# A change to a kernel

A Trainium2 kernel in Tile. Each change is traced through the code before it is run; then its result is given, and at the end why.

## The inputs

From the reference program:

~~~python
D_MODEL = 1024
BATCH = 1
SEQ = 512
DEPTH = 1
HEAD_DIM = 64
POOL_WINDOWS = (2, 4, 8, 16)
POOL_WIDTH = D_MODEL // 4
POOL_GROUP = POOL_WIDTH // len(POOL_WINDOWS)
RWKV_WIDTH = 3 * D_MODEL // 8
RWKV_HEADS = RWKV_WIDTH // HEAD_DIM
DECAY_LORA = 64
ICLR_LORA = 64
GATE_LORA = 128
VRES_LORA = 32
RWKV_GN_EPS = 64e-5
RWKV_COLS = 3 * RWKV_WIDTH + DECAY_LORA + ICLR_LORA + GATE_LORA
MLSTM_WIDTH = D_MODEL - POOL_WIDTH - RWKV_WIDTH
MLSTM_HEADS = MLSTM_WIDTH // HEAD_DIM
MLSTM_CONV = 4
MLSTM_CHUNK = 64
MLSTM_COLS = 4 * MLSTM_WIDTH + 2 * MLSTM_HEADS
D_MIX = POOL_WIDTH + RWKV_WIDTH + MLSTM_WIDTH
D_IN = POOL_WIDTH + RWKV_COLS + MLSTM_COLS
N_EXPERTS = 32
TOP_K = 4
D_FF = D_MODEL
SWIGLU_LIMIT = 7.0
SWIGLU_ALPHA = 1.702
MOE_BLOCK = 256
LN_EPS = 1e-5
DEEPNORM_ALPHA = (2 * DEPTH) ** 0.25
DEEPNORM_BETA = (8 * DEPTH) ** -0.25
kernel_name = 'hybrid_pool_rwkv7_mlstm_moe_deepnorm'
F32 = jnp.float32
~~~

The reference program's inputs, by name, type and shape:

~~~text
x: float32 [1, 512, 1024]
w_in: float32 [1, 1024, 3212]
pool_w: float32 [1, 4, 64, 64]
pool_scale: float32 [1, 256]
rwkv_mu: float32 [1, 1408]
rwkv_w0: float32 [1, 384]
rwkv_w2: float32 [1, 64, 384]
rwkv_a0: float32 [1, 384]
rwkv_a2: float32 [1, 64, 384]
rwkv_g2: float32 [1, 128, 384]
rwkv_kk_scale: float32 [1, 384]
rwkv_ka: float32 [1, 384]
rwkv_rk: float32 [1, 6, 64]
rwkv_lnx_g: float32 [1, 384]
rwkv_lnx_b: float32 [1, 384]
rwkv_v0: float32 [0, 384]
rwkv_v1: float32 [0, 1024, 32]
rwkv_v2: float32 [0, 32, 384]
mlstm_conv_w: float32 [1, 4, 768]
mlstm_conv_b: float32 [1, 768]
mlstm_b_i: float32 [1, 6]
mlstm_b_f: float32 [1, 6]
mlstm_norm_g: float32 [1, 384]
w_out: float32 [1, 1024, 1024]
ln1_g: float32 [1, 1024]
ln1_b: float32 [1, 1024]
router_w: float32 [1, 1024, 32]
router_b: float32 [1, 32]
w_gate_up: float32 [1, 32, 1024, 2048]
b_gate_up: float32 [1, 32, 2048]
w_down: float32 [1, 32, 1024, 1024]
b_down: float32 [1, 32, 1024]
ln2_g: float32 [1, 1024]
ln2_b: float32 [1, 1024]
~~~

## The kernel

This version passes the check below. Parts that the changes do not touch are left out, as marked.

~~~python
import math
from contextlib import ExitStack
import numpy as np
import concourse.bass as bass
import concourse.tile as tile
from concourse import mybir
import concourse._compat as _compat
def _warn_once_fixed(msg, *args, **kwargs):
    kwargs.pop("level", None)
_compat.warn_once_per_call_stack = _warn_once_fixed
_compat.log.warn_once_per_call_stack = _warn_once_fixed
try:
    bass.log.warn_once_per_call_stack = _warn_once_fixed
except Exception:
    pass
F32 = mybir.dt.float32
F32R = mybir.dt.float32r
BF = mybir.dt.bfloat16
I32 = mybir.dt.int32
U32 = mybir.dt.uint32
AF = mybir.ActivationFunctionType
OP = mybir.AluOpType
AX = mybir.AxisListType
PSUM = bass.MemoryType.PSUM
DRAM = bass.MemoryType.DRAM
T, D, NT, NK = 512, 1024, 4, 8
NE, FF = 32, 1024
KAPPA = math.exp(-0.5)
ALPHA = 2.0 ** 0.25
CAP = 96
OB = 104
PADROWS = 128
CONST_W = {}
def _consts():
    P = np.arange(128)
    cols = {}
    cols["ident"] = np.eye(128)
    strict = (P[:, None] < P[None, :]).astype(np.float64)
    incl = (P[:, None] <= P[None, :]).astype(np.float64)
    cols["mask2"] = np.concatenate([strict, incl], 1)
    cols["mneg"] = np.where(incl > 0, 0.0, -1e30)
    cols["bd1"] = (P[:, None] // 64 == P[None, :] // 64).astype(np.float64)
    sel = np.zeros((128, 3, 128))
    for j in range(3):
        for q in range(128):
            sel[2 * j + q // 64, j, q] = 1.0
    cols["sel"] = sel.reshape(128, 384)
    rc = np.zeros((128, 2, 16))
    rp = np.zeros((128, 2))
    for j in range(2):
        for h in range(2):
            w = (2, 4, 8, 16)[2 * j + h]
            rc[64 * h:64 * h + 64, j, :] = 1.0 / np.minimum(np.arange(16) + 1, w)
            rp[64 * h:64 * h + 64, j] = 1.0 / w
    cols["rc"] = rc.reshape(128, 32)
    cols["rp"] = rp
    cols["iota32"] = np.tile(np.arange(32)[None], (128, 1))
    cols["iota96"] = np.tile(np.arange(CAP)[None], (128, 1))
    cols["tok"] = P[:, None] + 128 * np.arange(4)[None] - T
    cols["pad"] = T + P[:, None]
    cols["cq"] = np.stack([P // 64, P // 32], 1)
    cols["bsel0"] = P[:, None] % 64 - P[None, :] // 64
    cols["bsel2"] = P[:, None] - P[None, :] // 32
    cols["bd2"] = (P[:, None] // 64 == np.arange(2)[None]).astype(np.float64)
    at, parts = {}, []
    n = 0
    for k, a in cols.items():
        at[k] = (n, a.shape[1])
        n += a.shape[1]
        parts.append(a)
    return np.concatenate(parts, 1).astype(np.float32), at
CONSTS, CAT = _consts()
PROWS = [("mu", 11), ("w0", 3), ("a0", 3), ("kks", 3), ("ka", 3), ("rk", 3),
# ... lines 74 to 78 left out
NPR = _n
SLOTS = {k: (2064 if k in "tuws" else 2048, n) for k, n in dict(x=2, y=1, z=1, r=4, l=1, m=4, b=1, t=1, u=1, w=1, s=1, c=1, q=1, k=1).items()}
WC = 536
EARLY, LATE = (0, 1, 5, 6, 7), (2, 3, 4)
RING = "rrrxxbrummmwstmyzqkc"
class Trunk:
    def __init__(self, ctx, tc, a):
        self.ctx, self.tc, self.nc, self.a = ctx, tc, tc.nc, a
    def setup(self):
        nc, tc, a = self.nc, self.tc, self.a
        self.cp = cp = self.ctx.enter_context(tc.tile_pool(name="const", bufs=1))
        self.dp = self.ctx.enter_context(tc.tile_pool(name="dram", bufs=1, space=DRAM))
        self.ident = cp.tile([128, 128], F32, name="ident")
        nc.sync.dma_start(self.ident, a["consts"][:, 0:128])
        self.C = cp.tile([128, CONSTS.shape[1] - 128], F32, name="cst")
        self.c = {k: self.C[:, o - 128:o - 128 + n] for k, (o, n) in CAT.items() if k != "ident"}
        e = cp.tile([128, 2], F32, name="eps")
        self.eps = {v: e[:, q:q + 1] for q, v in enumerate((1e-5, 64e-5))}
        for v, col in self.eps.items():
            nc.vector.memset(col, v)
        self.wd = self.dp.tile([6, T], F32, name="wd")
        self.tab = self.dp.tile([NE * 512, 2], F32, name="tab")
        self.hd = self.dp.tile([T + PADROWS, D], F32, name="hd")
        self.yd = self.dp.tile([T + PADROWS, D], F32, name="yd")
    def params(self):
        nc, a, cp = self.nc, self.a, self.sp
        prow = cp.tile([NPR, 128], F32, name="prow")
# ... lines 106 to 114 left out
        self.pc = cp.tile([128, NPR], F32, name="pcol")
        nc.vector.tensor_copy(self.pc, p[:, :NPR])
        self.omm = cp.tile([128, 11], F32, name="omm")
        nc.vector.tensor_scalar(self.omm, self.col("mu", 0, 11), -1.0, 1.0, OP.mult, OP.add)
        self.half = cp.tile([128, 9], F32, name="half")
        for i, key in enumerate(("w0", "a0", "ka")):
            nc.vector.tensor_scalar(self.half[:, 3 * i:3 * i + 3], self.col(key, 0, 3), 0.5, None, OP.mult)
    def slot(self, tag, name, dt=F32):
        n, bufs = SLOTS[tag]
        return self.gp.tile([128, n], dt, name=name, tag=tag, bufs=bufs)
    def col(self, key, j, n=1):
        return self.pc[:, PAT[key] + j:PAT[key] + j + n]
    def bank(self, tag="ps"):
        return self.ps.tile([128, 512], F32, name=tag, tag=tag, bufs=4 if tag == "ps" else 2)
    def split(self, src, hi, lo, eng=None):
        nc = self.nc
        self.hi_ins = nc.scalar.activation(hi, src, AF.Copy)
        return (eng or nc.vector).tensor_tensor(lo, src, hi, OP.subtract)
    def wtiles(self, k, n):
        return [self.wp.tile([128, WC], dt, name=nm, tag=nm, bufs=self.wbufs[nm])[:, :k * n].rearrange("p (k c) -> p k c", k=k)
                for nm, dt in (("wraw", F32), ("whi", F32R), ("wlo", F32R))]
    def bcast(self, t, src, n):
        return self.nc.scalar.dma_start(t, bass.AP(tensor=src.tensor, offset=src.offset, ap=[[0, 128], [1, n]]))
# ... lines 138 to 157 left out
    def load_w(self, c0, n, m, eng=None):
        src = self.a["w_in"].rearrange("(k p) c -> p k c", p=128)
        out = []
        for q in range(0, NK, m):
            raw, hi, lo = self.wtiles(m, n)
            self.nc.sync.dma_start(raw, src[:, q:q + m, c0:c0 + n])
            self.split(raw, hi, lo, eng)
            out += [(hi[:, k], lo[:, k]) for k in range(m)]
        return out
    def inproj_T(self, c0, eng=None):
        nc = self.nc
        w = self.load_w(c0, 128, 4, eng) if c0 != 1408 else self.w0
        p = self.bank("pi")
        for k in range(NK):
            xh, xl = self.xhi[k // 4][:, k % 4], self.xlo[k // 4][:, k % 4]
            hi, lo = w[k]
            nc.tensor.matmul(p, hi, xh, start=(k == 0), stop=False)
            nc.tensor.matmul(p, hi, xl, start=False, stop=False)
            nc.tensor.matmul(p, lo, xh, start=False, stop=(k == NK - 1))
        return p
    def ml_vo(self):
# ... lines 179 to 212 left out
        for i in range(NT):
            V = self.V1[:, i, :, 0:64]
            mean = self.sp.tile([128, 6], F32, name="vmean", bufs=2)
# ... lines 216 to 238 left out
    def ml_gates(self, gt):
        nc = self.nc
        bias = self.sp.tile([6, 2], F32, name="gbias")
        ps = []
        for q, b in enumerate(("mlstm_b_i", "mlstm_b_f")):
            b = self.a[b]
            nc.sync.dma_start(bias[:, q:q + 1], bass.AP(tensor=b.tensor, offset=b.offset, ap=[[1, 6], [1, 1]]))
            p = self.bank()
            for i in range(NT):
                nc.tensor.transpose(p[0:6, 128 * i:128 * i + 128], gt[:, i, 6 * q:6 * q + 6], self.ident)
            ps.append(p)
        ig, fg = (z[0:6, 1536:2048] for z in self.sqk)
        g, m, QT = self.wdad[0:6], self.cv[0:6, 1024:1536], self.cv[:, 1536:2048]
        ab = u = QT[0:6]
        w = fg
        v4 = lambda x: x.rearrange("p (i t) -> p i t", i=4)
        nc.gpsimd.memset(QT, 0.0)
        nc.gpsimd.memset(m, 1.0)
        nc.gpsimd.memset(v4(m)[:, :, 0:1], 0.0)
        nc.scalar.activation(ig, ps[0][0:6], AF.Identity, bias=bias[:, 0:1])
        nc.scalar.activation(fg, ps[1][0:6], AF.Identity, bias=bias[:, 1:2])
# ... lines 260 to 266 left out
        nc.vector.tensor_tensor(w, g, m, OP.subtract)
        nc.sync.dma_start(self.wd, w)
        nc.vector.tensor_tensor(v4(QT[32:38]), v4(u), v4(w)[:, :, 127:128].to_broadcast([6, 4, 128]), OP.add)
        nc.vector.tensor_copy(QT[64:70, 0:128], w[:, 0:128])
        nc.vector.tensor_tensor(v4(QT[64:70])[:, 1:4], v4(w)[:, 1:4], v4(m)[:, 0:3, 127:128].to_broadcast([6, 3, 128]), OP.add)
        nc.vector.tensor_scalar(QT[96:102], m, -1.0, None, OP.mult)
        nc.scalar.activation(QT[32:38], QT[32:38], AF.Exp)
        nc.scalar.activation(QT[64:70], QT[64:70], AF.Exp)
        nc.scalar.activation(QT[96:102], QT[96:102], AF.Exp)
        self.gate_rows = QT
        wl = self.wl = g[:, 0:4]
        nc.vector.tensor_copy(wl, v4(QT[64:70])[:, :, 127])
    def ml_decays(self):
        nc, QT = self.nc, self.gate_rows
        p = self.bank("pm")
        for j in range(3):
            nc.tensor.matmul(p[:, 4 * j:4 * j + 4], self.c["sel"][0:6, j * 128:j * 128 + 128], self.wl, start=True, stop=True)
        self.cdec = self.sp.tile([128, 3, 4], F32, name="cdec")
        nc.vector.tensor_copy(self.cdec, p[:, :12].rearrange("p (j i) -> p j i", j=3))
        p = self.bank("pm")
        for i in range(NT):
            nc.tensor.transpose(p[:, i * 128:i * 128 + 128], QT[:, i * 128:i * 128 + 128], self.ident)
        self.Q = self.sp.tile([128, 4, 4, 6], F32, name="Q")
        nc.vector.tensor_copy(self.Q, p.rearrange("p (i q r) -> p i q r", i=4, q=4)[:, :, :, 0:6])
    def ml_ready(self):
        self.ml_decays()
        nc = self.nc
        self.mlc = [self.slot(n, "mlc") for n in "cz"]
        self.Cb = [z[:, 1536:1926].rearrange("p (j v) -> p j v", j=3) for z in self.sqk]
        self.CF = self.sV1[:, 1560:1950].rearrange("p (j v) -> p j v", j=3)
        for z in self.sqk:
            nc.gpsimd.memset(z[:, 1536:1926], 0.0)
    def ml_scores(self, i):
# ... lines 300 to 303 left out
        DW = s[0][:, 0:768].rearrange("p (h t) -> p h t", h=6)
        ke = s[1].rearrange("p (h v) -> p h v", h=6)
        nc.sync.dma_start(DW, bass.AP(tensor=self.wd.tensor, offset=self.wd.offset + i * 128, ap=[[0, 128], [T, 6], [1, 128]]))
        nc.vector.tensor_tensor(DW, DW, c["mneg"].unsqueeze(1).to_broadcast([128, 6, 128]), OP.add)
        for h in range(6):
            self.exp_ins = nc.scalar.activation(DW[:, h], DW[:, h], AF.Exp, bias=self.Q[:, i, 0, h:h + 1])
# ... lines 310 to 316 left out
        if i < NT - 1:
            pk = self.bank("pi")
            for j in range(3):
                nc.tensor.transpose(pk[:, j * 128:j * 128 + 128], self.k2[j][:, t], self.ident)
            nc.vector.tensor_tensor(ke, pk[:, :384].rearrange("p (h c) -> p h c", h=6),
                                    self.Q[:, i, 1].unsqueeze(2).to_broadcast([128, 6, 64]), OP.mult)
        return s
    def ml_state(self, i, s, st):
        nc = self.nc
        t = slice(i * 128, i * 128 + 128)
        DW = s[0][:, 0:768].rearrange("p (h t) -> p h t", h=6)
# ... lines 328 to 359 left out
    def ml_out(self, i, s):
# ... lines 361 to 365 left out
        mrs = self.sp.tile([128, 4, 6], F32, name="mrs", bufs=2)
# ... lines 367 to 371 left out
        nc.vector.reduce_sum(v, y, axis=AX.X)
# ... lines 373 to 379 left out
    def rsqrt(self, y, v, eps, t):
        nc = self.nc
        i = nc.scalar.activation(y, v, AF.Sqrt, bias=self.eps[eps])
        if self.exp_ins is not None:
            self.after(i, self.exp_ins)
        nc.vector.reciprocal(y, y)
        nc.vector.scalar_tensor_tensor(t, v, eps, y, OP.add, OP.mult)
        nc.vector.scalar_tensor_tensor(t, t, -0.5, y, OP.mult, OP.mult)
        nc.vector.scalar_tensor_tensor(y, t, 1.5, y, OP.add, OP.mult)
    def head_norm(self, src, dst, eps):
        nc, sm = self.nc, self.sp
        st = sm.tile([128, 6, 6], F32, name="bst", bufs=2)
        mv = sm.tile([128, 6, 2], F32, name="bmv", bufs=2)
        rs = sm.tile([128, 4, 6], F32, name="brs", bufs=2)
        for h in range(6):
            nc.vector.bn_stats(st[:, h], src[:, h])
            nc.vector.bn_aggr(mv[:, h], st[:, h])
        self.rsqrt(rs[:, 1], mv[:, :, 1], eps, rs[:, 2])
        nc.vector.scalar_tensor_tensor(rs[:, 3], mv[:, :, 0], -1.0, rs[:, 1], OP.mult, OP.mult)
        for h in range(6):
            nc.scalar.activation(dst[:, h], src[:, h], AF.Identity, bias=rs[:, 3, h:h + 1], scale=rs[:, 1, h:h + 1])
# ... lines 401 to 432 left out
    def shift_mix(self, p, j, dst):
        nc = self.nc
        nc.scalar.activation(dst, p, AF.Copy, scale=self.omm[:, j:j + 1])
        nc.vector.scalar_tensor_tensor(dst[:, 1:], p[:, :T - 1], self.col("mu", j), dst[:, 1:], OP.mult, OP.add)
    def rwkv_lora(self):
# ... lines 438 to 443 left out
        self.wdad, self.gd = s[:, 768:1280], s[:, 1280:1792]
        self.one = self.sp.tile([128, 4, 129], BF, name="one")
# ... lines 446 to 460 left out
        self.bon = self.sp.tile([128, NT, 3, 2], F32, name="bon")
        self.bonT = self.sp.tile([128, 512], F32, name="bonT")
        nc.gpsimd.memset(self.bonT, 0.0)
        self.Fs = self.sp.tile([128, 3, NT], F32, name="Fs")
        self.M, self.Yrk = [], []
        sm = [self.slot("m", f"M{i}") for i in range(NT)]
# ... lines 467 to 476 left out
    def rwkv_prep(self, j):
        nc, c = self.nc, self.c
        h = self.half
        def proj(n):
            return self.inproj_T(256 + {"r": 0, "k": 384, "v": 768}[n] + 128 * j, nc.gpsimd if j else None)
# ... lines 482 to 484 left out
        kt, at, bt, u = s1[:, 0:512], s1[:, 1548:2060], nr, kk
        v4 = lambda x: x.rearrange("p (i t) -> p i t", i=4)
# ... lines 487 to 493 left out
        mid = self.sp.tile([128, 4, 1], F32, name="mid", bufs=2)
# ... lines 495 to 528 left out
        def flip(src, dst, eng):
            p = self.bank()
            for i in range(NT):
                nc.tensor.transpose(p[:, i * 128:(i + 1) * 128], src[:, i * 128:(i + 1) * 128], self.ident)
            (nc.scalar.activation(dst, p.rearrange("p (i c) -> p i c", i=NT), AF.Copy) if eng else
             nc.vector.tensor_copy(dst, p.rearrange("p (i c) -> p i c", i=NT)))
# ... lines 535 to 550 left out
    def rwkv_scores(self, j, first=False):
        nc, c = self.nc, self.c
        at, bt, kt, cj = self.pj[j]
# ... lines 554 to 567 left out
        for i in range(NT):
            ti = slice(i * 128, i * 128 + 128)
            tm = self.sp.tile([128, 2, 2, 128], F32, name="mkv", tag="mkv", bufs=2)
# ... lines 571 to 592 left out
    def rwkv_base(self):
# ... lines 594 to 599 left out
        md, xd = (self.dp.tile([128, 24, 32], F32, name=n) for n in ("md", "xd"))
# ... lines 601 to 625 left out
    def after(self, ins, what, how=mybir.DependencyClass.NoSync):
        self.tc.add_manual_dep(ins.ins, what.ins.name, mybir.DependencyInfo(how, mybir.DependencyReason.DATA),
                               reason="storage")
# ... lines 629 to 631 left out
        self.XT, self.X = [], []
# ... lines 633 to 661 left out
    def rwkv_inv(self, i):
        nc = self.nc
        put = nc.vector.tensor_copy
        X, XT, M, R = self.X[i], self.XT[i], self.M[i][0], self.R[i]
        xtc, xc = (z[:, 6 * i:6 * i + 6] for z in self.base_out)
        W = R.rearrange("p h c -> p (h c)").rearrange("p (k h c) -> p k h c", k=2, h=6)
        m = M.rearrange("p h t -> p (h t)")
        AT = m[:, 0:384].rearrange("p (j t) -> p j t", j=3)
        U = m[:, 384:768].rearrange("p (h v) -> p h v", h=6)
        YB = self.yb[:, 384 * i:384 * i + 384].rearrange("p (h v) -> p h v", h=6)
        q6 = lambda z, n=192: z[:, :n].rearrange("p (h s) -> p h s", h=6)
        YA = q6(self.yb[:, 1536 + 192 * i:]) if i < 2 else q6(self.ys[:, 192 * (i - 2):])
# ... lines 674 to 717 left out
    def rwkv_chain(self, i, st, w):
        nc = self.nc
        W, AT, U = w
        yrk = self.Yrk[i]
        if i == 0:
            U = W[:, 1]
# ... lines 724 to 743 left out
        py = self.bank()
# ... lines 745 to 752 left out
    def rwkv_bonus(self):
        nc = self.nc
        for i in range(NT):
            b = self.Vt[:, i]
            bon = self.bon[:, i].rearrange("p j h -> p (j h)")
            d = nc.gpsimd.tensor_tensor(b.rearrange("p (h v) -> p h v", h=6), b.rearrange("p (h v) -> p h v", h=6),
                                    bon.unsqueeze(2).to_broadcast([128, 6, 64]), OP.mult)
            for x in self.x_ins.values():
                self.after(d, x)
            nc.gpsimd.tensor_tensor(b, b, self.lnxb, OP.add)
    def rwkv_post(self, i):
        nc = self.nc
        yf = self.Yrk[i]
        y = yf.rearrange("p (h v) -> p h v", h=6)
        self.head_norm(y, y, 64e-5)
        p = self.bank()
        nc.tensor.matmul(p[:, :384], self.gd[:, i * 128:(i + 1) * 128], self.g2t, start=True, stop=True)
        nc.vector.tensor_tensor(yf, yf, self.lnxg, OP.mult)
        nc.vector.tensor_tensor(yf, yf, self.Vt[:, i], OP.add)
        nc.vector.tensor_tensor(yf, yf, p[:, :384], OP.mult)
        return yf
    def prod3(self, o, x, w, first, last):
        nc = self.nc
        nc.tensor.matmul(o, x[0], w[0], start=first, stop=False)
        nc.tensor.matmul(o, x[0], w[1], start=False, stop=False)
        nc.tensor.matmul(o, x[1], w[0], start=False, stop=last)
    def out_weights(self):
        nc = self.nc
        w = [self.slot(n, f"wo{q}", F32R) for q, n in enumerate("xxbmmm")]
        self.mr = [self.slot(n, "mr", F32R)[:, :2048] for n in "ws"]
        at = [(z[:, 1024 * q:1024 * q + 512], z[:, 1024 * q + 512:1024 * q + 1024]) for z in w for q in range(2)]
        self.wo = [[None] * NK for _ in range(2)]
        for n, (z, k) in enumerate([(z, k) for ks in (EARLY, LATE) for z in range(2) for k in ks]):
            raw, hi, lo = (v[:, 0] for v in self.wtiles(1, 512)) if n < 4 else (self.wraw(), *at[n - 4])
            self.ring_ins = nc.sync.dma_start(raw, self.a["w_out"][k * 128:k * 128 + 128, 512 * z:512 * z + 512])
            self.split(raw, hi, lo, nc.gpsimd)
            self.after(self.hi_ins, self.xt_ins)
            self.wo[z][k] = (hi, lo)
    def wraw(self):
        return self.wp.tile([128, WC], F32, name="wraw", tag="wraw", bufs=self.wbufs["wraw"])[:, :512]
    def residual(self):
        nc = self.nc
        self.res = []
        for q in range(2):
            s = self.slot("yq"[q], f"res{q}")
            for j in range(2):
                r = s[:, j * 1024:j * 1024 + 1024]
                d = nc.sync.dma_start(r, self.a["x"][(2 * q + j) * 128:(2 * q + j + 1) * 128])
                self.after(d, self.inv_ins)
                self.res.append(r)
    def out_proj(self, i, y, ks):
        nc = self.nc
        t = slice(i * 128, i * 128 + 128)
        o, n = (0, 5) if ks is EARLY else (1280, 3)
        hi, lo = (self.mr[i % 2][:, o + 128 * n * q:o + 128 * n * (q + 1)].rearrange("p (k t) -> p k t", k=n) for q in range(2))
        if ks is EARLY:
            for k, src in ((0, self.Yp[0][i]), (1, self.Yp[1][i])):
                nc.scalar.activation(hi[:, k], src, AF.Copy)
                nc.gpsimd.tensor_tensor(lo[:, k], src, hi[:, k], OP.subtract)
        p = self.bank("pi")
        for k in range(3):
            nc.tensor.transpose(p[:, k * 128:k * 128 + 128], y[:, k * 128:k * 128 + 128], self.ident)
        self.split(p[:, :384].rearrange("p (k t) -> p k t", k=3), hi[:, n - 3:], lo[:, n - 3:])
        r = self.res[i]
        for z in range(2):
            c = slice(512 * z, 512 * z + 512)
            p = self.bank()
            for q, k in enumerate(ks):
                self.prod3(p, [hi[:, q], lo[:, q]], self.wo[z][k], q == 0, q == n - 1)
            if ks is EARLY:
                nc.vector.scalar_tensor_tensor(r[:, c], r[:, c], ALPHA, p, OP.mult, OP.add)
            else:
                nc.vector.tensor_tensor(r[:, c], r[:, c], p, OP.add)
        if ks is LATE:
            self.layer_norm(self.sp, r, self.lng, self.lnb)
            nc.scalar.dma_start(self.hd[t], r)
    def norm_params(self):
        nc, sp = self.nc, self.sp
        z = sp.tile([128, 2, 2, 128], F32, name="mkv", tag="mkv", bufs=2).rearrange("p a b c -> p (a b c)")
        self.lg = z[:, 0:128].rearrange("p (i e) -> p i e", i=NT)
        self.mk = z[:, 128:256].rearrange("p (i e) -> p i e", i=NT)
        self.v8 = z[:, 256:288].rearrange("p (i e) -> p i e", i=NT)
        self.sm = z[:, 288:292]
        self.val = z[:, 292:308].rearrange("p (i k) -> p i k", i=NT)
        self.G = sp.tile([128, 2, 2, 128], F32, name="mkv", tag="mkv", bufs=2).rearrange("p a b c -> p (a b) c")[:, :, 0:96]
        self.i8 = sp.tile([128, NT, 8], U32, name="i8")
        s = self.slot("t", "ln1")
        self.lng, self.lnb = s[:, 0:1024], s[:, 1024:2048]
        for t, n in ((self.lng, "ln1_g"), (self.lnb, "ln1_b")):
            src = self.a[n]
            d = nc.scalar.dma_start(t, bass.AP(tensor=src.tensor, offset=src.offset, ap=[[0, 128], [1, D]]))
            self.after(d, self.ml_ins)
        s = self.slot("z", "slots")
        self.S = s[:, 0:1536].rearrange("p (i k s) -> p i k s", i=4, k=4)
        self.lt = [s[:, 1536 + 128 * q:1664 + 128 * q] for q in range(2)]
        self.rw = s[:, 1792:2048].rearrange("p (k e) -> p k e", k=NK)
        nc.sync.dma_start(self.rw, self.a["router_w"].rearrange("(k p) e -> p k e", p=128))
        self.rb = self.sp.tile([128, NE], F32, name="rb")
        self.bcast(self.rb, self.a["router_b"], NE)
    def bias_loads(self):
        nc, b, g = self.nc, self.a["b_down"], self.a["b_gate_up"]
        src = lambda q, w: bass.AP(tensor=g.tensor, offset=g.offset + 1024 * q, ap=[[2048, NE], [w, 1024 // w], [1, w]])
        self.braw = [self.wraw()[0:96] for _ in range(2)]
        for q in range(2):
            nc.sync.dma_start(self.braw[q], bass.AP(tensor=b.tensor, offset=b.offset + 512 * q, ap=[[0, 3], [D, NE], [1, 512]]))
        s = self.slot("u", "braw")
        self.graw = [s[:, 512 * q:512 * q + 512] for q in range(3)]
        for q in range(2):
            for h in range(2):
                nc.sync.dma_start(self.graw[q][64 * h:64 * h + 64], src(q, 512))
        for q in range(2):
            nc.sync.dma_start(self.graw[2][:, 256 * q:256 * q + 256], src(q, 256))
    def biases(self):
        nc = self.nc
        self.bdn = self.slot("k", "bdn", F32R)
        for q, raw in enumerate(self.braw):
            hi = self.bdn[0:96, 512 * q:512 * q + 512]
            nc.scalar.activation(hi, raw, AF.Copy)
            nc.gpsimd.tensor_tensor(hi[64:96], raw[64:96], hi[64:96], OP.subtract)
        s = self.slot("l", "mb", F32R)
        z = [s[:, 512 * q:512 * q + 512] for q in range(4)]
        self.b0, self.b2 = z[0:2], z[2:4]
        for n, raw in enumerate(self.graw):
            nc.scalar.activation(z[n], raw, AF.Copy)
            if n < 2:
                nc.gpsimd.tensor_tensor(z[n][64:128], raw[64:128], z[n][64:128], OP.subtract)
            else:
                nc.gpsimd.tensor_tensor(z[3], raw, z[2], OP.subtract)
    def layer_norm(self, sm, r, g, b):
        nc = self.nc
        st = sm.tile([128, 2, 6], F32, name="lst", bufs=2)
        mv = sm.tile([128, 8], F32, name="lmv", bufs=2)
        for q in range(2):
            nc.vector.bn_stats(st[:, q], r[:, 512 * q:512 * q + 512])
        nc.vector.bn_aggr(mv[:, 0:2], st)
        self.rsqrt(mv[:, 3:4], mv[:, 1:2], 1e-5, mv[:, 4:5])
        nc.vector.scalar_tensor_tensor(mv[:, 5:6], mv[:, 0:1], -1.0, mv[:, 3:4], OP.mult, OP.mult)
        for q in range(2):
            c = slice(512 * q, 512 * q + 512)
            nc.scalar.activation(r[:, c], r[:, c], AF.Identity, bias=mv[:, 5:6], scale=mv[:, 3:4])
            nc.vector.tensor_tensor(r[:, c], r[:, c], g[:, c], OP.mult)
            nc.gpsimd.tensor_tensor(r[:, c], r[:, c], b[:, c], OP.add)
    def route_logits(self, i):
        nc, sp, c = self.nc, self.sp, self.c
        r = self.res[i]
        if i == 0:
            self.hT = self.slot("m", "hT")
        hT = self.hT[:, 1024 * (i % 2):1024 * (i % 2) + 1024].rearrange("p (k t) -> p k t", k=NK)
        for q in range(2):
            p = self.bank()
            for k in range(4):
                nc.tensor.transpose(p[:, k * 128:k * 128 + 128], r[:, (4 * q + k) * 128:(4 * q + k) * 128 + 128], self.ident)
            nc.scalar.activation(hT[:, 4 * q:4 * q + 4], p.rearrange("p (k t) -> p k t", k=4), AF.Copy)
        p = self.bank("pm")
        for k in range(NK):
            o = 32 * (k % 4)
            nc.tensor.matmul(p[o:o + 32, 0:128], self.rw[:, k], hT[:, k], start=(k < 4), stop=(k >= 4))
        lt = self.lt[i % 2]
        nc.vector.tensor_copy(lt, p[:, 0:128])
        nc.tensor.transpose(p[:, 128:256], lt, self.ident)
        nc.vector.reduce_sum(self.lg[:, i], p[:, 128:256].rearrange("p (c e) -> p e c", c=4), axis=AX.X)
    def route_slots(self, i0, i1):
        nc, sp, c = self.nc, self.sp, self.c
        if i0 == 0:
            z = self.slot("c", "ohv")
            self.oh = z[:, 0:512].rearrange("p (i k e) -> p i k e", i=4, k=4)
            self.V = z[:, 512:1536].rearrange("p (i k c) -> p i k c", i=4, k=4)
        n, t = i1 - i0, slice(i0, i1)
        i4 = lambda x: x.rearrange("p i k e -> p (i k) e")
        oh, V, S = i4(self.oh[:, t]), i4(self.V[:, t]), i4(self.S[:, t])
        lg, v8, i8, sm = self.lg[:, t], self.v8[:, t], self.i8[:, t], self.sm[:, t]
        nc.vector.tensor_tensor(lg, lg, self.rb.unsqueeze(1).to_broadcast([128, n, NE]), OP.add)
        for i in range(i0, i1):
            nc.vector.max(self.v8[:, i], self.lg[:, i])
            nc.vector.max_index(self.i8[:, i], self.v8[:, i], self.lg[:, i])
        idx, gate, dest = (self.ro[:, q, t] for q in range(3))
        flat = lambda x: x.rearrange("p i k -> p (i k)")
        wide = lambda x, m: flat(x).unsqueeze(2).to_broadcast([128, 4 * n, m])
        nc.vector.tensor_copy(idx, i8[:, :, 0:4])
        nc.vector.tensor_tensor(oh, c["iota32"].unsqueeze(1).to_broadcast([128, 4 * n, NE]), wide(idx, NE), OP.is_equal)
        nc.vector.reduce_sum(self.mk[:, t], self.oh[:, t].rearrange("p i k e -> p i e k"), axis=AX.X)
        nc.vector.tensor_copy(self.mkb[:, t], self.mk[:, t])
        p = self.bank("pi")
        for i in range(i0, i1):
            o = p[:, NE * i:NE * i + NE]
            for ii in range(i):
                nc.tensor.matmul(o, self.onesb, self.mkb[:, ii], start=(ii == 0), stop=False)
            nc.tensor.matmul(o, self.trib, self.mkb[:, i], start=(i == 0), stop=True)
        nc.vector.tensor_tensor(gate, v8[:, :, 0:4], v8[:, :, 0:1].to_broadcast([128, n, 4]), OP.subtract)
        nc.scalar.activation(gate, gate, AF.Exp)
        V0, V1 = V[:, :, 0:32], V[:, :, 32:64]
        pb = p[:, NE * i0:NE * i1].rearrange("p (i e) -> p i e", i=n).unsqueeze(2).to_broadcast([128, n, 4, NE])
        nc.vector.tensor_tensor(self.V[:, t, :, 0:32], self.oh[:, t], pb, OP.mult)
        nc.vector.reduce_sum(flat(dest), V0, axis=AX.X)
        nc.vector.tensor_tensor(S, c["iota96"].unsqueeze(1).to_broadcast([128, 4 * n, CAP]), wide(dest, CAP), OP.is_equal)
        nc.vector.reduce_sum(sm, gate, axis=AX.X)
        nc.vector.reciprocal(sm, sm)
        nc.vector.tensor_tensor(gate, gate, sm.unsqueeze(2).to_broadcast([128, n, 4]), OP.mult)
        nc.gpsimd.tensor_tensor(V1, oh, wide(gate, NE), OP.mult)
        val = self.val[:, t]
        nc.vector.tensor_tensor(val, c["tok"][:, t].unsqueeze(2).to_broadcast([128, n, 4]), dest, OP.subtract)
        nc.vector.tensor_tensor(V0, oh, wide(val, NE), OP.mult)
        p = self.bank()
        for k in range(4 * n):
            nc.tensor.matmul(p[0:CAP, 0:64], S[:, k], V[:, k], start=(k == 0), stop=(k == 4 * n - 1))
        nc.vector.tensor_tensor(self.tt, p[0:CAP, 0:64], self.tt, OP.add)
    def out_init(self, i):
        nc = self.nc
        r = self.res[i]
        G = self.G[:, i]
# ... lines 963 to 966 left out
        GT = self.sp.tile([96, 128], F32R, name="GT", bufs=2)
# ... lines 968 to 975 left out
    def routing_setup(self):
        nc, sp, c = self.nc, self.sp, self.c
        self.onesb = sp.tile([128, 128], BF, name="onesb")
        nc.gpsimd.memset(self.onesb, 1.0)
        self.trib = sp.tile([128, 128], BF, name="trib")
        nc.vector.tensor_copy(self.trib, c["mask2"][:, 0:128])
        self.mkb = sp.tile([128, NT, NE], BF, name="mkb")
        self.ro = self.cp.tile([128, 3, NT, 4], F32, name="ro")
        self.tt = sp.tile([CAP, 64], F32, name="tt")
# ... lines 985 to 990 left out
    def tables(self):
        nc, cp, c = self.nc, self.cp, self.c
        self.gidx = cp.tile([CAP, NE], I32, name="gidx")
        self.sidx = cp.tile([128, 2, NE], I32, name="sidx")
        self.gate = cp.tile([128, 2, NE], F32, name="gate")
        nc.vector.tensor_copy(self.gidx, self.tt[:, 0:32])
        p = self.bank()
        for g, n in enumerate((64, 32)):
            for o in range(0, 128, n):
                nc.tensor.matmul(p[o:o + n, 64 * g:64 * g + 64], self.ident[0:CAP, 64 * g:64 * g + n], self.tt, start=True, stop=True)
        for g in range(2):
            o = 64 * g
            nc.vector.tensor_scalar(self.sidx[:, g], p[:, o:o + 32], 2.0 + 2 * g, c["cq"][:, g:g + 1], OP.mult, OP.add)
            nc.vector.tensor_copy(self.gate[:, g], p[:, o + 32:o + 64])
        p = self.bank()
        for i in range(NT):
            nc.tensor.matmul(p[:, :NE], self.onesb, self.mkb[:, i], start=(i == 0), stop=(i == NT - 1))
        self.cnti = cp.tile([128, NE], I32, name="cnti")
        nc.vector.tensor_copy(self.cnti, p[:, :NE])
        self.mxi = cp.tile([128, 1], I32, name="mxi")
        mx = self.sp.tile([128, 1], F32, name="mx")
        nc.vector.reduce_max(mx, p[:, :NE], axis=AX.X)
        nc.vector.tensor_copy(self.mxi, mx)
    def moe_pools(self, ctx):
        tc = self.tc
        self.nchunk = 0
        self.mw = ctx.enter_context(tc.tile_pool(name="moe", bufs=1, reuse_waits="tile"))
        self.mps = ctx.enter_context(tc.tile_pool(name="mps", bufs=1, space=PSUM))
    def chunk(self):
        tag = RING[self.nchunk % len(RING)]
        self.nchunk += 1
        return self.slot(tag, "wc")[:, 0:2048], self.ring_ins if self.nchunk <= len(RING) else None
    def load(self, dst, src, gate):
        i = self.nc.sync.dma_start(dst, src)
        if gate is not None:
            self.after(i, gate)
    def load_gu(self, e):
        out = []
        for k in range(NK):
            w, gate = self.chunk()
            self.load(w, self.a["w_gate_up"][e, k * 128:(k + 1) * 128], gate)
            out.append(w)
        return out
    def load_dn(self, e):
        out = []
        for k in range(0, NK, 2):
            w, gate = self.chunk()
            self.load(w.rearrange("p (k c) -> p k c", k=2), self.a["w_down"][e, k * 128:(k + 2) * 128].rearrange("(k p) c -> p k c", p=128), gate)
            out += [w[:, 0:1024], w[:, 1024:2048]]
        return out
    def expert_gather(self, e):
        x = self.mw.tile([128, D], F32, name="xg", bufs=2)
        self.nc.gpsimd.indirect_dma_start(out=x[0:CAP], out_offset=None, in_=self.hd,
                                          in_offset=bass.IndirectOffsetOnAxis(ap=self.gidx[:, e:e + 1], axis=0))
        return x
    def tbank(self):
        return self.mps.tile([128, 512], F32, name="tr", tag="tr", bufs=3)
    def expert_xT(self, e, x):
        nc = self.nc
        xT = self.mw.tile([128, NK, CAP], F32, name="xT", bufs=2)
        for q in range(2):
            p = self.tbank()
            for k in range(4):
                nc.tensor.transpose(p[:, k * CAP:k * CAP + CAP], x[0:CAP, (4 * q + k) * 128:(4 * q + k) * 128 + 128], self.ident[0:CAP, 0:CAP])
            nc.scalar.activation(xT[:, 4 * q:4 * q + 4], p[:, :4 * CAP].rearrange("p (k t) -> p k t", k=4), AF.Copy)
        sel = self.mw.tile([128, 2, 128], F32R, name="sel", bufs=2)
        nc.vector.tensor_scalar(sel[:, 0], self.c["bsel0"], 2.0 * e, None, OP.is_equal)
        nc.vector.tensor_scalar(sel[:, 1], self.c["bsel2"], 4.0 * e, None, OP.is_equal)
        return xT, sel
    def gu(self, xT, sel):
        p = [self.mps.tile([128, 512], F32, name=f"gu{q}") for q in range(3)]
        mm = self.nc.tensor.matmul
        for q in range(2):
            mm(p[q], sel[:, 0], self.b0[q], start=True, stop=False)
            mm(p[2], sel[:, 1], self.b2[q], start=(q == 0), stop=False)
        return p
    def gu_mm(self, p, k, xT, w):
        mm = self.nc.tensor.matmul
        w4 = w.rearrange("p (s c f) -> p c s f", s=2, c=4)
        def low():
            for q in range(2):
                for h in range(2):
                    mm(p[q][64 * h:64 * h + 64], xT[:, k, 0:64], w[:, 1024 * q + 512 * h:1024 * q + 512 * h + 512], start=False, stop=(k == NK - 1))
        def high():
            for c in range(4):
                mm(p[2][32 * c:32 * c + 32], xT[:, k, 64:96], w4[:, c], start=False, stop=(k == NK - 1))
        for f in ((high, low) if k % 2 else (low, high)):
            f()
    def swiglu(self, p):
        nc = self.nc
        t = self.mw.tile([128, 2304], F32, name="glu")
        sg, ln, out = t[:, 0:768], t[:, 768:1536], t[:, 1536:2304]
        for o, n, g, l in ((0, 512, p[0], p[1]), (512, 256, p[2][:, 0:256], p[2][:, 256:512])):
            c = slice(o, o + n)
            nc.vector.tensor_scalar(out[:, c], g, 7.0, None, OP.min)
            nc.scalar.activation(sg[:, c], out[:, c], AF.Sigmoid, scale=1.702)
            nc.vector.tensor_scalar(ln[:, c], l, 7.0, -7.0, OP.min, OP.max)
            nc.vector.scalar_tensor_tensor(out[:, c], ln[:, c], 1.0, out[:, c], OP.add, OP.mult)
            nc.vector.tensor_tensor(out[:, c], out[:, c], sg[:, c], OP.mult)
        return out
    def swiglu_T(self, t):
        nc = self.nc
        aT = self.mw.tile([128, 6, 128], F32, name="aT")
        for z0, n in ((0, 4), (4, 2)):
            p = self.tbank()
            for z in range(n):
                nc.tensor.transpose(p[:, z * 128:z * 128 + 128], t[:, (z0 + z) * 128:(z0 + z) * 128 + 128], self.ident)
            nc.scalar.activation(aT[:, z0:z0 + n], p[:, 0:128 * n].rearrange("p (z t) -> p z t", z=n), AF.Copy)
        return aT
    def dn(self, e, aT, wd):
        nc, mm = self.nc, self.nc.tensor.matmul
        p0 = self.mps.tile([128, 512], F32, name="dn0")
        p2 = self.mps.tile([128, 512], F32, name="dn2")[:, 0:256]
        for k in range(NK):
            def low():
                for h in range(2):
                    mm(p0[64 * h:64 * h + 64], aT[:, k % 4, 64 * (k // 4):64 * (k // 4) + 64], wd[k][:, 512 * h:512 * h + 512], start=(k == 0), stop=(k == NK - 1))
            def high():
                for c in range(4):
                    mm(p2[32 * c:32 * c + 32], aT[:, 4 + k % 2, 32 * (k // 2):32 * (k // 2) + 32], wd[k][:, 256 * c:256 * c + 256], start=(k == 0), stop=(k == NK - 1))
# ... lines 1111 to 1113 left out
        for g, p in enumerate((p0, p2)):
            n = 512 >> g
            o = self.mw.tile([128, n], F32, name=f"eo{g}")
# ... lines 1117 to 1147 left out
    def overflow(self):
        nc, tc = self.nc, self.tc
        most = nc.values_load(self.mxi[0:1, 0:1], min_val=0, max_val=T)
        with tc.If(most > CAP):
            with ExitStack() as ctx:
                pool = ctx.enter_context(tc.tile_pool(name="ov", bufs=1))
                wp = ctx.enter_context(tc.tile_pool(name="ovw", bufs=4))
                ps = ctx.enter_context(tc.tile_pool(name="ovp", bufs=1, space=PSUM))
                one = pool.tile([1, OB], F32, name="one1")
# ... lines 1157 to 1163 left out
    def overflow_table(self, pool):
        nc, c = self.nc, self.c
        v = pool.tile([NE, 512, 2], F32, name="otab")
# ... lines 1167 to 1169 left out
        pay = pool.tile([128, NT, 4, 2], F32, name="opay")
        at = pool.tile([128, NT, 4], I32, name="oat")
# ... lines 1172 to 1178 left out
    def overflow_block(self, pool, wp, ps, one, e, s0):
        nc, a = self.nc, self.a
        de = bass.ds(e, 1)
        tb = pool.tile([OB, 2], F32, name="otb")
        nc.sync.dma_start(tb, self.tab.rearrange("(e s) c -> e s c", e=NE)[de, s0:s0 + OB].rearrange("o s c -> (o s) c"))
        ti = pool.tile([OB, 1], I32, name="oti")
        nc.vector.tensor_copy(ti, tb[:, 0:1])
        x = pool.tile([OB, D], F32, name="ox")
        nc.gpsimd.indirect_dma_start(out=x, out_offset=None, in_=self.hd, in_offset=bass.IndirectOffsetOnAxis(ap=ti[:, 0:1], axis=0))
        bb = pool.tile([1, 2 * D], F32, name="obb")
        nc.sync.dma_start(bb, a["b_gate_up"][de])
        def flip(src, name):
            dst = pool.tile([128, NK, OB], F32, name=name)
            for q in range(2):
                p = ps.tile([128, 512], F32, name="otr", tag="otr", bufs=2)
                for k in range(4):
                    nc.tensor.transpose(p[:, k * OB:k * OB + OB], src[:, (4 * q + k) * 128:(4 * q + k) * 128 + 128], self.ident[0:OB, 0:OB])
                nc.vector.tensor_copy(dst[:, 4 * q:4 * q + 4], p[:, :4 * OB].rearrange("p (k t) -> p k t", k=4))
            return dst
        def product(xT, w, n, b):
            p = [ps.tile([OB, 512], F32, name=f"op{q}") for q in range(n // 512)]
            for k in range(NK):
                wt = wp.tile([128, 2 * D], F32, name="ow")[:, :n]
                nc.sync.dma_start(wt, w[de, k * 128:(k + 1) * 128].rearrange("o p c -> (o p) c"))
                for q in range(n // 512):
                    nc.tensor.matmul(p[q], xT[:, k], wt[:, 512 * q:512 * q + 512], start=(k == 0), stop=(b is None and k == NK - 1))
            if b is not None:
                for q in range(n // 512):
                    nc.tensor.matmul(p[q], one, b[:, 512 * q:512 * q + 512], start=False, stop=True)
            return p
        p = product(flip(x, "oxT"), a["w_gate_up"], 2 * D, bb)
        act = pool.tile([OB, D], F32, name="oact")
        sg = pool.tile([OB, 512], F32, name="osg")
        ln = pool.tile([OB, 512], F32, name="oln")
# ... lines 1213 to 1220 left out
        o = pool.tile([OB, D], F32, name="oo")
        for q in range(2):
            nc.vector.tensor_scalar(o[:, 512 * q:512 * q + 512], p[q], tb[:, 1:2], None, OP.mult)
        nc.gpsimd.indirect_dma_start(out=self.yd, out_offset=bass.IndirectOffsetOnAxis(ap=ti[:, 0:1], axis=0),
                                     in_=o, in_offset=None, compute_op=OP.add)
    def tail(self, out):
        nc, tc, a = self.nc, self.tc, self.a
        self.exp_ins = None
        with tc.tile_pool(name="tail", bufs=1, reuse_waits="tile") as tp:
            g = tp.tile([128, D], F32, name="g2")
            b = tp.tile([128, D], F32, name="b2")
            self.bcast(g, a["ln2_g"], D)
            self.bcast(b, a["ln2_b"], D)
            for i in range(NT):
                t = slice(i * 128, i * 128 + 128)
                r = tp.tile([128, D], F32, name="yt", bufs=4)
                nc.sync.dma_start(r, self.yd[t])
                self.layer_norm(tp, r, g, b)
                (nc.scalar if i % 2 else nc.sync).dma_start(out[t], r)
def trunk(tc, a, out):
    nc = tc.nc
    with ExitStack() as ctx:
# ... lines 1243 to 1245 left out
        with ExitStack() as c0:
            t.gp = c0.enter_context(tc.tile_pool(name="gp", bufs=1))
            with ExitStack() as c1:
                t.wp = c1.enter_context(tc.tile_pool(name="wp", bufs=1))
                t.sp = c1.enter_context(tc.tile_pool(name="small", bufs=1))
                t.ps = c1.enter_context(tc.tile_pool(name="psum", bufs=1, space=PSUM))
# ... lines 1252 to 1292 left out
                for i in range(NT):
                    t.out_proj(i, ym[i], EARLY)
                yr = [t.rwkv_post(i) for i in range(NT)]
                t.norm_params()
                t.biases()
                for i in range(NT):
                    t.out_proj(i, yr[i], LATE)
                for i in range(NT):
                    t.route_logits(i)
                t.route_slots(0, 3)
                t.route_slots(3, 4)
                t.tables()
# ... lines 1305 to 1311 left out
NAMES = ['x', 'w_in', 'pool_w', 'pool_scale', 'rwkv_mu', 'rwkv_w0', 'rwkv_w2', 'rwkv_a0', 'rwkv_a2', 'rwkv_g2',
         'rwkv_kk_scale', 'rwkv_ka', 'rwkv_rk', 'rwkv_lnx_g', 'rwkv_lnx_b', 'mlstm_conv_w', 'mlstm_conv_b',
         'mlstm_b_i', 'mlstm_b_f', 'mlstm_norm_g', 'w_out', 'ln1_g', 'ln1_b', 'router_w', 'router_b',
         'w_gate_up', 'b_gate_up', 'w_down', 'b_down', 'ln2_g', 'ln2_b']
def kernel(**inputs):
    import concourse.bacc as bacc
    from concourse.bass_utils import run_bass_kernel_spmd
    nc = bacc.Bacc("TRN2", target_bir_lowering=False, num_devices=1)
    arrays = {n: np.ascontiguousarray(np.asarray(inputs[n])[0]) for n in NAMES}
    arrays["consts"] = CONSTS
    args = {n: nc.dram_tensor(n, a.shape, mybir.dt.from_np(a.dtype), kind="ExternalInput").ap() for n, a in arrays.items()}
    out = nc.dram_tensor("out", (T, D), F32, kind="ExternalOutput").ap()
    with tile.TileContext(nc) as tc:
        trunk(tc, args, out)
    r = run_bass_kernel_spmd(nc, [arrays], core_ids=[0])
    return r.results[0]["out"].reshape(1, T, D)
~~~

## The check

Each version is built for the chip and then run in the instruction-level simulator with its race detector on. The run must end, and the outputs must be finite and agree with the reference within bounds. A version can fail by a data race, a semaphore race, a deadlock, NaN or inf, wrong values, a read of memory that it has not written, or a refusal by the build. The simulator fills memory that was never written with NaN and refuses most reads of bytes that still belong to an earlier tile. Tile gives a tile its slot at its first write; tiles of one tag take their slots in the order in which the code first writes them, while other ready work may be reordered; a deadlock over slots is found when the kernel is built.

## Change 1, to the kernel above

~~~diff
--- before.py
+++ after.py
@@ -40,11 +40,11 @@
     cols["mask2"] = np.concatenate([strict, incl], 1)
     cols["mneg"] = np.where(incl > 0, 0.0, -1e30)
     cols["bd1"] = (P[:, None] // 64 == P[None, :] // 64).astype(np.float64)
-    sel = np.zeros((128, 3, 128))
+    sel = np.zeros((128, 128))
     for j in range(3):
         for q in range(128):
-            sel[2 * j + q // 64, j, q] = 1.0
-    cols["sel"] = sel.reshape(128, 384)
+            sel[32 * j + 2 * j + q // 64, q] = 1.0
+    cols["sel"] = sel
     rc = np.zeros((128, 2, 16))
     rp = np.zeros((128, 2))
     for j in range(2):
@@ -274,13 +274,14 @@
         nc.scalar.activation(QT[64:70], QT[64:70], AF.Exp)
         nc.scalar.activation(QT[96:102], QT[96:102], AF.Exp)
         self.gate_rows = QT
-        wl = self.wl = g[:, 0:4]
-        nc.vector.tensor_copy(wl, v4(QT[64:70])[:, :, 127])
+        self.wl = self.wdad[:, 0:4]
+        for j in range(3):
+            nc.vector.tensor_copy(self.wl[32 * j:32 * j + 6], v4(QT[64:70])[:, :, 127])
     def ml_decays(self):
         nc, QT = self.nc, self.gate_rows
         p = self.bank("pm")
         for j in range(3):
-            nc.tensor.matmul(p[:, 4 * j:4 * j + 4], self.c["sel"][0:6, j * 128:j * 128 + 128], self.wl, start=True, stop=True)
+            nc.tensor.matmul(p[:, 4 * j:4 * j + 4], self.c["sel"][32 * j:32 * j + 6], self.wl[32 * j:32 * j + 6], start=True, stop=True)
         self.cdec = self.sp.tile([128, 3, 4], F32, name="cdec")
         nc.vector.tensor_copy(self.cdec, p[:, :12].rearrange("p (j i) -> p j i", j=3))
         p = self.bank("pm")
@@ -824,8 +825,10 @@
             else:
                 nc.vector.tensor_tensor(r[:, c], r[:, c], p, OP.add)
         if ks is LATE:
-            self.layer_norm(self.sp, r, self.lng, self.lnb)
-            nc.scalar.dma_start(self.hd[t], r)
+            self.mv[i] = self.ln_stats(self.sp, r)
+    def norm_rows(self, i):
+        self.ln_apply(self.res[i], self.mv[i], self.lng, self.lnb)
+        self.nc.scalar.dma_start(self.hd[i * 128:i * 128 + 128], self.res[i])
     def norm_params(self):
         nc, sp = self.nc, self.sp
         z = sp.tile([128, 2, 2, 128], F32, name="mkv", tag="mkv", bufs=2).rearrange("p a b c -> p (a b c)")
@@ -849,6 +852,24 @@
         nc.sync.dma_start(self.rw, self.a["router_w"].rearrange("(k p) e -> p k e", p=128))
         self.rb = self.sp.tile([128, NE], F32, name="rb")
         self.bcast(self.rb, self.a["router_b"], NE)
+        self.mv = [None] * NT
+        gb, col, rwb, sums, ones = self.lt[0][0:16], self.lt[1][:, 0:16], s[:, 0:256], s[:, 256:320], s[:, 512:640]
+        for q, n in enumerate(("ln1_g", "ln1_b")):
+            nc.sync.dma_start(gb[8 * q:8 * q + 8], self.a[n].rearrange("(k p) -> k p", p=128))
+        nc.gpsimd.memset(ones, 1.0)
+        p = self.bank("pm")
+        nc.tensor.transpose(p[:, 0:16], gb, self.ident[0:16, 0:16])
+        nc.vector.tensor_copy(col, p[:, 0:16])
+        wide = lambda x: x.unsqueeze(2).to_broadcast([128, NK, NE])
+        rwb = rwb.rearrange("p (k e) -> p k e", k=NK)
+        nc.gpsimd.tensor_tensor(rwb, self.rw, wide(col[:, 8:16]), OP.mult)
+        nc.gpsimd.tensor_tensor(self.rw, self.rw, wide(col[:, 0:8]), OP.mult)
+        nc.vector.reduce_sum(sums[:, 0:32], rwb.rearrange("p k e -> p e k"), axis=AX.X)
+        nc.vector.reduce_sum(sums[:, 32:64], self.rw.rearrange("p k e -> p e k"), axis=AX.X)
+        p = self.bank("pm")
+        nc.tensor.matmul(p[:, 0:64], ones, sums, start=True, stop=True)
+        nc.vector.tensor_tensor(self.rb, p[:, 0:32], self.rb, OP.add)
+        nc.vector.scalar_tensor_tensor(self.rw, p[:, 32:64].unsqueeze(1).to_broadcast([128, NK, NE]), -1.0 / D, self.rw, OP.mult, OP.add)
     def bias_loads(self):
         nc, b, g = self.nc, self.a["b_down"], self.a["b_gate_up"]
         src = lambda q, w: bass.AP(tensor=g.tensor, offset=g.offset + 1024 * q, ap=[[2048, NE], [w, 1024 // w], [1, w]])
@@ -878,15 +899,18 @@
                 nc.gpsimd.tensor_tensor(z[n][64:128], raw[64:128], z[n][64:128], OP.subtract)
             else:
                 nc.gpsimd.tensor_tensor(z[3], raw, z[2], OP.subtract)
-    def layer_norm(self, sm, r, g, b):
+    def ln_stats(self, sm, r):
         nc = self.nc
         st = sm.tile([128, 2, 6], F32, name="lst", bufs=2)
-        mv = sm.tile([128, 8], F32, name="lmv", bufs=2)
+        mv = sm.tile([128, 8], F32, name="lmv", bufs=4)
         for q in range(2):
             nc.vector.bn_stats(st[:, q], r[:, 512 * q:512 * q + 512])
         nc.vector.bn_aggr(mv[:, 0:2], st)
         self.rsqrt(mv[:, 3:4], mv[:, 1:2], 1e-5, mv[:, 4:5])
         nc.vector.scalar_tensor_tensor(mv[:, 5:6], mv[:, 0:1], -1.0, mv[:, 3:4], OP.mult, OP.mult)
+        return mv
+    def ln_apply(self, r, mv, g, b):
+        nc = self.nc
         for q in range(2):
             c = slice(512 * q, 512 * q + 512)
             nc.scalar.activation(r[:, c], r[:, c], AF.Identity, bias=mv[:, 5:6], scale=mv[:, 3:4])
@@ -911,6 +935,7 @@
         nc.vector.tensor_copy(lt, p[:, 0:128])
         nc.tensor.transpose(p[:, 128:256], lt, self.ident)
         nc.vector.reduce_sum(self.lg[:, i], p[:, 128:256].rearrange("p (c e) -> p e c", c=4), axis=AX.X)
+        nc.vector.scalar_tensor_tensor(self.lg[:, i], self.lg[:, i], self.mv[i][:, 3:4], self.rb, OP.mult, OP.add)
     def route_slots(self, i0, i1):
         nc, sp, c = self.nc, self.sp, self.c
         if i0 == 0:
@@ -921,7 +946,6 @@
         i4 = lambda x: x.rearrange("p i k e -> p (i k) e")
         oh, V, S = i4(self.oh[:, t]), i4(self.V[:, t]), i4(self.S[:, t])
         lg, v8, i8, sm = self.lg[:, t], self.v8[:, t], self.i8[:, t], self.sm[:, t]
-        nc.vector.tensor_tensor(lg, lg, self.rb.unsqueeze(1).to_broadcast([128, n, NE]), OP.add)
         for i in range(i0, i1):
             nc.vector.max(self.v8[:, i], self.lg[:, i])
             nc.vector.max_index(self.i8[:, i], self.v8[:, i], self.lg[:, i])
@@ -1235,7 +1259,7 @@
                 t = slice(i * 128, i * 128 + 128)
                 r = tp.tile([128, D], F32, name="yt", bufs=4)
                 nc.sync.dma_start(r, self.yd[t])
-                self.layer_norm(tp, r, g, b)
+                self.ln_apply(r, self.ln_stats(tp, r), g, b)
                 (nc.scalar if i % 2 else nc.sync).dma_start(out[t], r)
 def trunk(tc, a, out):
     nc = tc.nc
@@ -1295,10 +1319,12 @@
                 yr = [t.rwkv_post(i) for i in range(NT)]
                 t.norm_params()
                 t.biases()
-                for i in range(NT):
-                    t.out_proj(i, yr[i], LATE)
-                for i in range(NT):
-                    t.route_logits(i)
+                for i in range(NT + 1):
+                    if i < NT:
+                        t.out_proj(i, yr[i], LATE)
+                    if i:
+                        t.route_logits(i - 1)
+                        t.norm_rows(i - 1)
                 t.route_slots(0, 3)
                 t.route_slots(3, 4)
                 t.tables()
~~~

### Trace

1. Hunks in order.
- `_consts`: `sel` goes from 384 columns to 128, with its entries at rows 32j+2j+q//64.
- `ml_gates`: `wl` becomes `self.wdad[:, 0:4]`, filled by three copies at partitions 0, 32 and 64.
- `ml_decays`: three matmuls take operands at partitions 32j and write columns 4j to 4j+4 of one "pm" bank.
- `out_proj` and the new `norm_rows`: statistics now, normalisation and the `hd` store later.
- `norm_params`: ln1 gain and bias are folded into `rw` and `rb`, with scratch in the "z" slot and two "pm" banks.
- `layer_norm` splits into `ln_stats` and `ln_apply`; "lmv" has 4 buffers.
- `route_logits` scales by rstd and adds `rb`; `route_slots` drops its `rb` add.
- `tail` calls the two halves; `trunk` interleaves projection, logits and normalisation.

2. Constants. For j=0 the ones sit at rows 0 and 1, for j=1 at 34 and 35, for j=2 at 68 and 69. Slices 0:6, 32:38 and 64:70 thus hold local rows 2j and 2j+1, as the old table did. Later offsets follow from `CAT`, and `C` has `CONSTS.shape[1] - 128` columns, 256 fewer. The load of `C` is left out of the listing, so nothing is claimed on it.

3. Who writes `wl`? `nc.vector.tensor_copy(self.wl[32 * j:32 * j + 6], v4(QT[64:70])[:, :, 127])` writes six rows by four columns at each of 0, 32 and 64. The matmuls read exactly these rows. Is `g`, which aliases rows 0:6, still needed? Its printed last read is `nc.vector.tensor_tensor(w, g, m, OP.subtract)`, earlier on the same engine and tracked by Tile. The copies have one SBUF input each, so no two-quadrant input pair arises. `wdad` is columns 768:1280 of a full-height slot, so rows 32:38 and 64:70 exist. Lora reads of it are partly left out; Tile's access history orders those already issued.

4. The three matmuls of `ml_decays`. `p = self.bank("pm")` is one [128, 512] fp32 tile, which is 2 KiB per partition, one bank.
- j=0: operands at partitions 0:6, output p[:, 0:4].
- j=1: operands at 32:38, output p[:, 4:8].
- j=2: operands at 64:70, output p[:, 8:12].

With K=6, each operand falls in a different 32-row group. The Trainium skill's TensorE page says the row of a tile position comes from where the operands start in SBUF, and that matmuls on different row groups run concurrently, starting about 4 ns apart. The old code used rows 0:6 for all three, one row group.

Do these outputs meet in PSUM? All three cover 128 partitions, hence all four quadrants, of the same bank. The columns are disjoint, but the Trainium skill's PSUM page says that two TensorE writes from different row tiles of one tiling mode into one bank and quadrant collide: an error at four or more fp32 columns per matmul. Here there are exactly four columns.

Does Tile order them? Its same-bank serialisation covers pairs of two engines; two TensorE instructions have queue order only, and row tiles are the stated exception. No wait runs from one matmul to the next; they read different rows, write different columns, and each has `start=True, stop=True`. Nothing printed stands between them. The single copy to `cdec` waits for them, but does not separate them. That is a PSUM bank conflict.

5. Is accumulation also harmed there? Each matmul is a whole group, so clearing the bank's bits loses no sum. Values would be right if the writes were kept apart.

6. `norm_params`. `gb` is `lt[0][0:16]`; DMAs fill rows 0:8 with the gain and 8:16 with the bias, 128 wide. The transpose gives [128, 16] with a 16×16 identity, and `col` takes it. GpSimd multiplies `rw` in SBUF only, which is legal. `rwb` is columns 0:256, `sums` 256:320 and `ones` 512:640 of the slot: disjoint, and each is written in full before its read. `S` later overwrites columns 0:1536; Tile orders that after the reads. `lt` is rewritten in `route_logits`, likewise ordered.

7. Arithmetic. The ones matmul spreads Σ b·w into columns 0:32 and Σ g·w into 32:64. `rw` becomes g·w − Σ(g·w)/1024, so r·rw equals (r − mean)·(g·w). Multiplying by `mv[:, 3:4]`, the rstd of the row's token, and adding `rb` gives the same logits. The final `scalar_tensor_tensor` on `rw` has one PSUM and one SBUF tensor, within the limit of one PSUM input. Dropping the add in `route_slots` avoids counting `rb` twice.

8. Interleave. Trip 0: out_proj(0). Trip 1: out_proj(1), logits(0), norm_rows(0). Trip 3: out_proj(3), logits(2), norm_rows(2). Trip 4: logits(3), norm_rows(3). Each `mv[i]` is set one trip before use. Four "lmv" buffers hold all four, so none is overwritten while live. Logits read the unnormalised row, and the in-place `ln_apply` waits for those transposes. Then `hd` is stored after it.

9. Slots. `hT` takes tag "m", 4 buffers, while `out_weights` holds three "m" slots for LATE weights. 3+1 fits, so logits(0) need not wait for out_proj(3) on the printed lines. PSUM: ps 4, pi 2 and pm 2 make eight banks, and each new "pm" tile is read out promptly. No slot cycle appears.

10. `tail`: `self.ln_apply(r, self.ln_stats(tp, r), g, b)` does the same work; two more [128, 8] buffers are 64 bytes. This closes.

11. Weighing. The router fold and the interleave hold up. The fault is in `ml_decays`: three row tiles write one bank in all quadrants with nothing between them but queue order. It is met before the router code. The forecast is a bank conflict reported as a race; the remaining doubt is whether the simulator models row tiles that finely.

Verdict before the run: it fails with a data race (chance of passing: 35 in 100).

### Result

The version failed with a data race.

~~~text
PsumBankConflict: PSUM bank conflict (core 0): PE WRITE(pm_2068) and the earlier PE WRITE(pm_2068) both use PSUM bank 6, partitions 0-31, and nothing orders them: the earlier instruction is PE instruction #981 and engine PE is only synchronized with PE instructions through #953. PSUM collision: two Tensor Engine matmuls from different row tiles (stationary operands at SBUF partitions 0 and 32, tiling mode 32x128) write the same PSUM bank quadrant (partitions 0-127 and 0-127) without ordering. The PE array runs different row tiles of one tiling mode concurrently; on trn2 this is NRT error 1004 (PSUM_COLLISION) at 4 or more fp32 columns per matmul and silently wrong sums at 1-2 columns.
Prior Instruction I-2069 :  PE Matmult wait:S[Activation_49]>=185 out=[dt.float32@pm_2068_set:[[512, 128], [1, 4]]] in=[dt.float32@lora_185_set+768:[[2048, 6], [1, 4]], dt.float32@cst_62_set+512:[[1067, 6], [1, 128]]] start_tensor_calc=True stop_tensor_calc=True tile_size=(32, 128) tile_position=(0, 0) 
Current Instruction I-2070 :  PE Matmult out=[dt.float32@pm_2068_set+4:[[512, 128], [1, 4]]] in=[dt.float32@lora_185_set+66304:[[2048, 6], [1, 4]], dt.float32@cst_62_set+34656:[[1067, 6], [1, 128]]] start_tensor_calc=True stop_tensor_calc=True tile_size=(32, 128) tile_position=(32, 0) 
~~~

## Trying a fix

Step 4 found this: I-2069 and I-2070 are the j=0 and j=1 matmuls of `ml_decays`, row tiles (0, 0) and (32, 0), both in `pm_2068`, bank 6. Here each row tile gets its own PSUM tile; j=2 collides likewise.

~~~diff
--- before.py
+++ after.py
@@ -280,9 +280,9 @@
     def ml_decays(self):
         nc, QT = self.nc, self.gate_rows
-        p = self.bank("pm")
+        self.cdec = self.sp.tile([128, 3, 4], F32, name="cdec")
         for j in range(3):
-            nc.tensor.matmul(p[:, 4 * j:4 * j + 4], self.c["sel"][32 * j:32 * j + 6], self.wl[32 * j:32 * j + 6], start=True, stop=True)
-        self.cdec = self.sp.tile([128, 3, 4], F32, name="cdec")
-        nc.vector.tensor_copy(self.cdec, p[:, :12].rearrange("p (j i) -> p j i", j=3))
+            p = self.bank("pm")
+            nc.tensor.matmul(p[:, 0:4], self.c["sel"][32 * j:32 * j + 6], self.wl[32 * j:32 * j + 6], start=True, stop=True)
+            nc.vector.tensor_copy(self.cdec[:, j], p[:, 0:4])
         p = self.bank("pm")
         for i in range(NT):
~~~

The j=0 and j=1 matmuls get the two "pm" banks. The j=2 matmul reuses the first only after the Vector copy of j=0, so that copy orders the two row tiles; the transposes after it likewise wait for the copy of j=1. Every tile is read before its slot is needed again, so no slot cycle arises. The remaining risk is a later fault in the router fold or the interleave, which the first failure could have hidden. Chance of passing: 83 in 100.

The patched version passed the check.

The run confirms that the message is gone and that the outputs agree with the reference; the patched version was not run on a chip. It cures the fault: j=0 and j=1 write different banks, and the Vector copy between j=0 and j=2 orders the pair that shares one. Given up are j=2's overlap with j=0 and the single copy to `cdec`. The router fold and the interleave passed only together.

## Why change 1 failed

Two TensorE writes from different row tiles of one tiling mode into one bank and quadrant can collide unless something beyond queue order separates them; disjoint columns do not help. The rule comes from the message and the Trainium skill's PSUM page. Before the change all three matmuls read rows 0:6, so they were one row tile and queue order was enough. A chip would be harmed: both sources give error 1004 at four or more columns.

The trace in hindsight. The forecast before the first run was right, and step 4 decided it. The doubt left in step 11, whether the simulator models row tiles that finely, is settled: it does. Step 5's remark that no sum is lost to cleared bits was not run by itself, though the patched version's values agree with the reference. Step 2 leaves the load of `C` open because its line is left out. The patched version keeps the smaller `sel` and the router fold and interleave of steps 6 to 9.

To carry over. When a change moves matmul operands to different 32-partition starts, check whether their outputs share a PSUM bank and quadrant: disjoint columns and TensorE queue order do not keep different row tiles of one tiling mode apart.
